# Row statistics for the first norm in the input-transpose phase, with row staging, loads and engine assignment reworked

A Trainium2 kernel in raw Bass, reviewed for correctness before it was run.

## The reference

~~~python
import math
import jax, jax.numpy as jnp
from jax import lax
import numpy as np
D_MODEL = 1024
BATCH = 1
SEQ = 1024
DEPTH = 1
DEC_BATCH = 8
DEC_SEQ = 8
PAST_LEN = 8192
PAGE_SIZE = 128
N_META = 16
SC_WIDTH = D_MODEL
SC_TAPS = 3
GDN_HEADS = 8
GDN_DK = 128
GDN_DV = 128
GDN_KEY = GDN_HEADS * GDN_DK
GDN_VAL = GDN_HEADS * GDN_DV
GDN_QKV = 2 * GDN_KEY + GDN_VAL
GDN_TAPS = 4
GDN_CHUNK = 64
D_FF = 2816
IN_COLS = 3 * SC_WIDTH + GDN_QKV + 2 * GDN_HEADS + GDN_VAL + 2 * D_MODEL
EPS = 1e-6
L2_EPS = 1e-6
kernel_name = 'macaron_gated_shortconv_deltanet_step'
def rmsnorm(x, g):
    xf = x.astype(jnp.float32)
    y = xf * lax.rsqrt(jnp.mean(xf * xf, axis=-1, keepdims=True) + EPS)
    return (y * g.astype(jnp.float32)).astype(x.dtype)
def l2norm(x):
    return x * lax.rsqrt(jnp.sum(x * x, axis=-1, keepdims=True) + L2_EPS)
def swiglu(x, w_gate, w_up, w_down):
    return (jax.nn.silu(x @ w_gate) * (x @ w_up)) @ w_down
def causal_dwconv(x, buf, w):
    taps = w.shape[0]
    l = x.shape[1]
    xp = jnp.concatenate([buf.astype(x.dtype), x], axis=1)
    y = xp[:, 0:l] * w[0]
    for j in range(1, taps):
        y = y + xp[:, j:j + l] * w[j]
    return y, xp[:, l:]
def split_columns(proj):
    sizes = (SC_WIDTH, SC_WIDTH, SC_WIDTH, GDN_QKV, GDN_HEADS, GDN_HEADS, GDN_VAL, D_MODEL, D_MODEL)
    offs = np.cumsum(sizes)[:-1].tolist()
    return jnp.split(proj, offs, axis=-1)
def gdn_chunked(q, k, v, log_a, beta, s0, chunk):
    b, l, h, dk = q.shape
    dv = v.shape[-1]
    n = l // chunk
    def blk(t):
        t = t.reshape((b, n, chunk, h) + t.shape[3:])
        return jnp.moveaxis(t, 3, 2)
    q, k, v, log_a, beta = blk(q), blk(k), blk(v), blk(log_a), blk(beta)
    g = jnp.cumsum(log_a, axis=-1)
    diff = g[..., :, None] - g[..., None, :]
    idx = jnp.arange(chunk)
    strict = idx[:, None] > idx[None, :]
    incl = idx[:, None] >= idx[None, :]
    dec_strict = jnp.exp(jnp.where(strict, diff, -jnp.inf))
    dec_incl = jnp.exp(jnp.where(incl, diff, -jnp.inf))
    a_kk = beta[..., :, None] * jnp.einsum('bnhid,bnhjd->bnhij', k, k) * dec_strict
    rhs = jnp.concatenate([beta[..., None] * v, (beta * jnp.exp(g))[..., None] * k], axis=-1)
    sol = lax.linalg.triangular_solve(a_kk, rhs, left_side=True, lower=True, unit_diagonal=True)
    u, w = sol[..., :dv], sol[..., dv:]
    a_qk = jnp.einsum('bnhid,bnhjd->bnhij', q, k) * dec_incl
    q_dec = q * jnp.exp(g)[..., None]
    g_last = g[..., -1]
    k_dec = k * jnp.exp(g_last[..., None] - g)[..., None]
    def step(s, xs):
        u_c, w_c, aqk_c, qd_c, kd_c, gl_c = xs
        nu = u_c - jnp.einsum('bhcd,bhde->bhce', w_c, s)
        o = jnp.einsum('bhcd,bhde->bhce', qd_c, s) + jnp.einsum('bhij,bhje->bhie', aqk_c, nu)
        s = jnp.exp(gl_c)[..., None, None] * s + jnp.einsum('bhcd,bhce->bhde', kd_c, nu)
        return s, o
    xs = tuple(jnp.moveaxis(t, 1, 0) for t in (u, w, a_qk, q_dec, k_dec, g_last))
    s_fin, o = lax.scan(step, s0, xs)
    o = jnp.transpose(o, (1, 0, 3, 2, 4)).reshape(b, l, h, dv)
    return o, s_fin
def gdn_mixer(qkv_pre, a_raw, b_raw, z, conv_buf, s0, conv_w, a_log, dt_bias, norm_g, segments):
    bsz, l, _ = qkv_pre.shape
    f32 = jnp.float32
    qkv, conv_buf = causal_dwconv(qkv_pre, conv_buf, conv_w)
    qkv = jax.nn.silu(qkv).astype(f32)
    q, k, v = jnp.split(qkv, [GDN_KEY, 2 * GDN_KEY], axis=-1)
    q = l2norm(q.reshape(bsz, l, GDN_HEADS, GDN_DK)) * (GDN_DK ** -0.5)
    k = l2norm(k.reshape(bsz, l, GDN_HEADS, GDN_DK))
    v = v.reshape(bsz, l, GDN_HEADS, GDN_DV)
    beta = jax.nn.sigmoid(b_raw.astype(f32))
    log_a = -jnp.exp(a_log.astype(f32)) * jax.nn.softplus(a_raw.astype(f32) + dt_bias.astype(f32))
    s = s0.astype(f32)
    outs = []
    start = 0
    for seg_len, chunk in segments:
        sl = slice(start, start + seg_len)
        o_seg, s = gdn_chunked(q[:, sl], k[:, sl], v[:, sl], log_a[:, sl], beta[:, sl], s, chunk)
        outs.append(o_seg)
        start += seg_len
    o = jnp.concatenate(outs, axis=1)
    zh = z.astype(f32).reshape(bsz, l, GDN_HEADS, GDN_DV)
    o = rmsnorm(o, norm_g) * jax.nn.silu(zh)
    return o.reshape(bsz, l, GDN_VAL).astype(qkv_pre.dtype), conv_buf, s.astype(s0.dtype)
def layer(x, sc_buf, gdn_buf, gdn_s, segments, w):
    (n_f1, f1_g, f1_u, f1_d, n_mix, w_in, sc_w, gc_w, a_log, dt_bias, g_norm,
     w_a, w_b, w_o, n_f2, f2_g, f2_u, f2_d) = w
    x = x + 0.5 * swiglu(rmsnorm(x, n_f1), f1_g, f1_u, f1_d)
    h = rmsnorm(x, n_mix)
    proj = h @ w_in
    sc_b, sc_c, sc_x, qkv_pre, a_raw, b_raw, z, gate_a, gate_b = split_columns(proj)
    conv_out, sc_buf = causal_dwconv(sc_c * sc_x, sc_buf, sc_w)
    y_a = sc_b * conv_out
    y_b, gdn_buf, gdn_s = gdn_mixer(qkv_pre, a_raw, b_raw, z, gdn_buf, gdn_s, gc_w,
                                    a_log, dt_bias, g_norm, segments)
    merged = jax.nn.sigmoid(gate_a) * (y_a @ w_a) + jax.nn.sigmoid(gate_b) * (y_b @ w_b)
    x = x + merged @ w_o
    x = x + 0.5 * swiglu(rmsnorm(x, n_f2), f2_g, f2_u, f2_d)
    return x, sc_buf, gdn_buf, gdn_s
def trunk(x, sc_bufs, gdn_bufs, gdn_states, segments, weights, norm_final):
    new_sc, new_gc, new_gs = [], [], []
    for i in range(DEPTH):
        x, sc, gc, gs = layer(x, sc_bufs[i], gdn_bufs[i], gdn_states[i], segments,
                              tuple(wt[i] for wt in weights))
        new_sc.append(sc)
        new_gc.append(gc)
        new_gs.append(gs)
    return rmsnorm(x, norm_final), jnp.stack(new_sc), jnp.stack(new_gc), jnp.stack(new_gs)
def setup_inputs(seed: int = 0) -> dict:
    key = jax.random.key(seed)
    ks = jax.random.split(key, 32)
    f32 = jnp.float32
    def nrm(k, shape, scale):
        return jax.random.normal(k, shape, f32) * scale
    def gain(k, shape):
        return 1.0 + 0.02 * jax.random.normal(k, shape, f32)
    dt = jnp.exp(jax.random.uniform(ks[14], (DEPTH, GDN_HEADS), f32, math.log(1e-3), math.log(1e-1)))
    dt_bias = dt + jnp.log(-jnp.expm1(-dt))
    a_log = jnp.log(jax.random.uniform(ks[13], (DEPTH, GDN_HEADS), f32, 1.0, 16.0))
    return {
        'x_prompt': nrm(ks[0], (BATCH, SEQ, D_MODEL), 1.0),
        'x_sample': nrm(ks[1], (DEC_BATCH, DEC_SEQ, D_MODEL), 1.0),
        'state_sconv': nrm(ks[2], (DEPTH, DEC_BATCH, SC_TAPS - 1, SC_WIDTH), 1.0),
        'state_gdn_conv': nrm(ks[3], (DEPTH, DEC_BATCH, GDN_TAPS - 1, GDN_QKV), 1.0),
        'state_gdn': nrm(ks[4], (DEPTH, DEC_BATCH, GDN_HEADS, GDN_DK, GDN_DV), 0.1),
        'meta_tokens': nrm(ks[5], (N_META, D_MODEL), 1.0),
        'norm_ffn1': gain(ks[6], (DEPTH, D_MODEL)),
        'ffn1_w_gate': nrm(ks[7], (DEPTH, D_MODEL, D_FF), D_MODEL ** -0.5),
        'ffn1_w_up': nrm(ks[8], (DEPTH, D_MODEL, D_FF), D_MODEL ** -0.5),
        'ffn1_w_down': nrm(ks[9], (DEPTH, D_FF, D_MODEL), D_FF ** -0.5),
        'norm_mix': gain(ks[10], (DEPTH, D_MODEL)),
        'w_in': nrm(ks[11], (DEPTH, D_MODEL, IN_COLS), D_MODEL ** -0.5),
        'sconv_w': nrm(ks[12], (DEPTH, SC_TAPS, SC_WIDTH), SC_TAPS ** -0.5),
        'gdn_conv_w': nrm(ks[15], (DEPTH, GDN_TAPS, GDN_QKV), GDN_TAPS ** -0.5),
        'gdn_a_log': a_log,
        'gdn_dt_bias': dt_bias,
        'gdn_norm': gain(ks[16], (DEPTH, GDN_DV)),
        'w_a_out': nrm(ks[17], (DEPTH, SC_WIDTH, D_MODEL), SC_WIDTH ** -0.5),
        'w_b_out': nrm(ks[18], (DEPTH, GDN_VAL, D_MODEL), GDN_VAL ** -0.5),
        'w_o': nrm(ks[19], (DEPTH, D_MODEL, D_MODEL), D_MODEL ** -0.5),
        'norm_ffn2': gain(ks[20], (DEPTH, D_MODEL)),
        'ffn2_w_gate': nrm(ks[21], (DEPTH, D_MODEL, D_FF), D_MODEL ** -0.5),
        'ffn2_w_up': nrm(ks[22], (DEPTH, D_MODEL, D_FF), D_MODEL ** -0.5),
        'ffn2_w_down': nrm(ks[23], (DEPTH, D_FF, D_MODEL), D_FF ** -0.5),
        'norm_final': gain(ks[24], (D_MODEL,)),
    }
def reference(x_prompt, x_sample, state_sconv, state_gdn_conv, state_gdn, meta_tokens,
              norm_ffn1, ffn1_w_gate, ffn1_w_up, ffn1_w_down, norm_mix, w_in, sconv_w,
              gdn_conv_w, gdn_a_log, gdn_dt_bias, gdn_norm, w_a_out, w_b_out, w_o,
              norm_ffn2, ffn2_w_gate, ffn2_w_up, ffn2_w_down, norm_final):
    weights = (norm_ffn1, ffn1_w_gate, ffn1_w_up, ffn1_w_down, norm_mix, w_in, sconv_w,
               gdn_conv_w, gdn_a_log, gdn_dt_bias, gdn_norm, w_a_out, w_b_out, w_o,
               norm_ffn2, ffn2_w_gate, ffn2_w_up, ffn2_w_down)
    bsz, seq = x_prompt.shape[0], x_prompt.shape[1]
    dt = x_prompt.dtype
    meta = jnp.broadcast_to(meta_tokens.astype(dt)[None], (bsz, N_META, D_MODEL))
    xp = jnp.concatenate([meta, x_prompt], axis=1)
    zero_sc = jnp.zeros((DEPTH, bsz, SC_TAPS - 1, SC_WIDTH), dt)
    zero_gc = jnp.zeros((DEPTH, bsz, GDN_TAPS - 1, GDN_QKV), dt)
    zero_gs = jnp.zeros((DEPTH, bsz, GDN_HEADS, GDN_DK, GDN_DV), dt)
    seg_prompt = ((N_META, N_META), (seq, GDN_CHUNK))
    yp, p_sc, p_gc, p_gs = trunk(xp, zero_sc, zero_gc, zero_gs, seg_prompt, weights, norm_final)
    y_prompt = yp[:, N_META:]
    dec_len = x_sample.shape[1]
    seg_sample = ((dec_len, dec_len),)
    y_sample, s_sc, s_gc, s_gs = trunk(x_sample, state_sconv, state_gdn_conv, state_gdn,
                                       seg_sample, weights, norm_final)
    return (y_prompt, y_sample, p_sc, p_gc, p_gs, s_sc, s_gc, s_gs)
_drawn_inputs = setup_inputs
def setup_inputs(seed=0):
    import zlib
    import numpy as np
    out = dict(_drawn_inputs(seed))
    spreads = {}
    factors = {'norm_ffn1': 4.212,
     'gdn_norm': 42.261,
     'norm_ffn2': 8.0,
     'norm_final': 22.963,
     'state_sconv': 3.15}
    for name, (base, spread) in spreads.items():
        noise = np.random.default_rng([zlib.crc32(name.encode()), seed]).standard_normal(out[name].shape)
        drawn = base * np.exp(spread * noise) if base else spread * noise
        out[name] = __import__('jax').numpy.asarray(drawn.astype(out[name].dtype))
    for name, factor in factors.items():
        out[name] = (out[name] * factor).astype(out[name].dtype)
    return out
~~~

## The kernel before

This version passed the check below.

Parts that the change does not touch are left out, as marked.

~~~python
from contextlib import ExitStack
import numpy as np
import concourse.bass as bass
from concourse import mybir
F32 = mybir.dt.float32
F32R = mybir.dt.float32r
ALU = mybir.AluOpType
ACT = mybir.ActivationFunctionType
P = 128
D = 1024
KC = D // P
FF = 2816
N_META = 16
SEQ = 1024
NS = 8
LS = 8
H = 8
PT = N_META + SEQ
T = PT + NS * LS
TH = T // 3
NB = 3
EPS = 1e-6
SC_T = 3
GC_T = 4
QKV = 3 * H * P
COL_B, COL_C, COL_X = 0, D, 2 * D
COL_QKV = 3 * D
COL_AB = COL_QKV + QKV
COL_Z = COL_AB + 2 * H
COL_GA = COL_Z + D
COL_GB = COL_GA + D
NT = T // P
TAIL = T - NT * P
NSEG = 1 + NS
PT_TAIL = PT - NT * P
LEVELS = 7
TAIL_LEVELS = 4
class Chain:
    def __init__(self, sem, base=0, turn=0, per=0):
        self.sem, self.base, self.turn, self.per, self.n = sem, base, turn, per, 0
    def link(self, eng, ins):
        ins.then_inc(self.sem, 1)
        self.n += 1
        eng.wait_ge(self.sem, self.turn * self.per + (self.base + self.n))
    def end(self):
        assert self.per in (0, self.n), (self.per, self.n)
        return self.base + self.n
class Scope:
    def __init__(self, nc, ctx, phase):
        self.nc, self.ctx, self.phase, self.sems = nc, ctx, phase, []
    def sb(self, name, shape, dt=F32):
        return self.ctx.enter_context(self.nc.sbuf_tensor(f"{self.phase}_{name}", shape, dt))
    def ps(self, name, shape):
        return self.ctx.enter_context(self.nc.psum_tensor(f"{self.phase}_{name}", shape, F32))
    def sem(self, name):
        handle = self.ctx.enter_context(self.nc.semaphore(f"{self.phase}_{name}"))
# ... lines 57 to 61 left out
    def clear(self):
        numbers = sorted(self.sems)
        while numbers:
            first = last = numbers.pop(0)
            while numbers and numbers[0] == last + 1:
                last = numbers.pop(0)
            self.nc.gpsimd.sem_clear(range(first, last + 1))
        self.nc.all_engine_barrier()
def third(b):
    return slice(b * TH, (b + 1) * TH)
class WeightStream:
    def __init__(self, s, slots):
        self.slots = slots
        self.raw = s.sb("w_raw", [P, slots, KC, P])
        self.hi = s.sb("w_hi", [P, slots, KC, P], F32R)
        self.lo = s.sb("w_lo", [P, slots, KC, P], F32R)
        self.raw_loaded = [s.sem(f"w_raw_loaded{k}") for k in range(slots)]
        self.raw_free = s.sem("w_raw_free")
        self.hi_done = s.sem("w_hi_done")
        self.lo_done = s.sem("w_lo_done")
        self.split_free = s.sem("w_split_free")
    def load(self, sp, i, per, j, src, shape=None):
        sp.wait_ge(self.raw_free, i * per + (j + 1))
        k = j % self.slots
        dst = self.raw[:, k, :, :]
        if shape is not None:
            dst = dst.rearrange("p k n -> p (k n)").rearrange("p (a b) -> p a b", a=shape)
        sp.dma_start(dst, src).then_inc(self.raw_loaded[k], 16)
    def split_hi(self, act, i, per, j):
        k = j % self.slots
        act.wait_ge(self.raw_loaded[k], i * (16 * per // self.slots) + 16 * (j // self.slots + 1))
        act.wait_ge(self.split_free, i * per + (j + 1))
        act.activation(self.hi[:, k, :, :], self.raw[:, k, :, :], ACT.Copy).then_inc(self.hi_done, 1)
    def split_lo(self, pool, i, per, j):
        k = j % self.slots
        pool.wait_ge(self.hi_done, i * per + (j + 1))
        pool.tensor_tensor(self.lo[:, k, :, :], self.raw[:, k, :, :], self.hi[:, k, :, :].bitcast(F32),
                           ALU.subtract).then_inc(self.lo_done, 1)
        pool.wait_ge(self.lo_done, i * per + (j + 1))
        pool.sem_inc(self.raw_free, 1)
    def credit_raw(self, pool):
        pool.sem_inc(self.raw_free, self.slots)
    def credit_split(self, pe):
        pe.sem_inc(self.split_free, self.slots - 1)
def three_passes(pe, out, w_hi, w_lo, x_hi, x_lo, first, last):
    pe.matmul(out, w_hi, x_hi, start=first, stop=False)
    pe.matmul(out, w_hi, x_lo, start=False, stop=False)
    return pe.matmul(out, w_lo, x_hi, start=False, stop=last)
def transpose_inputs(nc, c, x, rstd, ident, ones, eps, gains, taps, sc_hist, gc_hist):
    x_prompt, x_sample, meta = c["x_prompt"], c["x_sample"], c["meta_tokens"]
    state_sconv, state_gdn_conv = c["state_sconv"], c["state_gdn_conv"]
    with ExitStack() as ctx:
        s = Scope(nc, ctx, "tr")
        NJ = 9
        rows = s.sb("rows", [P, 3, D])
        hist = s.sb("hist", [P, QKV + D])
        sq = s.sb("sq", [P, 2, KC, P])
        ps = [s.ps(f"ps{k}", [P, 4, P]) for k in range(4)]
        sums = [s.ps(f"sums{k}", [P, 4, P]) for k in range(3)]
        rows_loaded = [s.sem(f"rows_loaded{k}") for k in range(3)]
        ident_loaded, hist_loaded, tables_loaded = s.sem("ident_loaded"), s.sem("hist_loaded"), s.sem("tables_loaded")
        turned = s.sem("turned")
        vec_out, act_out = s.sem("vec_out"), s.sem("act_out")
        squared, summed, logged = s.sem("squared"), s.sem("summed"), s.sem("logged")
        consts_set = s.sem("consts_set")
        NHIST = (QKV + D) // P
        tail_rows = N_META + NS * LS
        block = s.block()
        @block.sync
        def _(sp):
            sp.dma_start(ident[:], c["identity"]).then_inc(ident_loaded, 16)
            for j in range(NJ):
                if j >= 3:
                    sp.wait_ge(turned, 2 * (j - 2))
                if j < 8:
                    sp.dma_start(rows[:, j % 3, :], x_prompt[0, j * P:(j + 1) * P, :]).then_inc(rows_loaded[j % 3], 16)
                else:
                    sp.dma_start(rows[0:N_META, j % 3, :], meta).then_inc(rows_loaded[j % 3], 16)
                    sp.dma_start(rows[N_META:tail_rows, j % 3, :],
                                 x_sample.rearrange("b t d -> (b t) d")).then_inc(rows_loaded[j % 3], 16)
            sp.dma_start(hist[0:NS * (GC_T - 1), 0:QKV],
                         state_gdn_conv[0].rearrange("s t c -> (s t) c")).then_inc(hist_loaded, 16)
            sp.dma_start(hist[0:NS * (SC_T - 1), QKV:QKV + D],
                         state_sconv[0].rearrange("s t c -> (s t) c")).then_inc(hist_loaded, 16)
            sp.dma_start(gains[:, :, :], c["gains"].rearrange("p (a k) -> p a k", a=4)).then_inc(tables_loaded, 16)
            sp.dma_start(taps[:, :], c["taps"]).then_inc(tables_loaded, 16)
            sp.wait_ge(tables_loaded, 32)
        @block.tensor
        def _(pe):
            def tile_sums(j):
                n = P if j < 8 else tail_rows
                pe.wait_ge(consts_set, 2)
                pe.wait_ge(squared, j + 1)
                for k in range(KC):
                    mm = pe.matmul(sums[j // 4][:, j % 4, 0:n], ones[:, :], sq[:, j % 2, k, 0:n], start=(k == 0), stop=(k == KC - 1))
                mm.then_inc(summed, 1)
            pe.wait_ge(ident_loaded, 16)
            for j in range(NJ):
                n = P if j < 8 else tail_rows
                pe.wait_ge(rows_loaded[j % 3], 16 * (j // 3 + 1) + (16 if j == 8 else 0))
                for hf in range(2):
                    q = 2 * j + hf
                    if q >= 4:
                        pe.wait_ge(vec_out if hf == 0 else act_out, (q - 4) // 2 + 1)
                    for c in range(4):
                        k = 4 * hf + c
                        mm = pe.transpose(ps[q % 4][:, c, 0:n], rows[0:n, j % 3, k * P:(k + 1) * P], ident[0:n, 0:n])
                    mm.then_inc(turned, 1)
                if j:
                    tile_sums(j - 1)
            tile_sums(NJ - 1)
            pe.wait_ge(hist_loaded, 32)
            for g in range(NHIST // 4):
                q = 2 * NJ + g
                pe.wait_ge(vec_out if q % 2 == 0 else act_out, (q - 4) // 2 + 1)
                n = NS * (GC_T - 1) if g < 6 else NS * (SC_T - 1)
                for c in range(4):
                    k = 4 * g + c
                    mm = pe.transpose(ps[q % 4][:, c, 0:n], hist[0:n, k * P:(k + 1) * P], ident[0:n, 0:n])
                mm.then_inc(turned, 1)
        def copies(eng, odd, done):
            copy = eng.copy if odd else eng.tensor_copy
            for q in range(odd, 2 * NJ + NHIST // 4, 2):
                eng.wait_ge(turned, q + 1)
                b = ps[q % 4]
                if q < 2 * NJ:
                    j, k = q // 2, 4 * (q % 2)
                    if j < 8:
                        copy(x[:, k:k + 4, N_META + j * P:N_META + (j + 1) * P], b[:, :, :]).then_inc(done, 1)
                    else:
                        copy(x[:, k:k + 4, 0:N_META], b[:, :, 0:N_META])
                        copy(x[:, k:k + 4, PT:T], b[:, :, N_META:tail_rows]).then_inc(done, 1)
                elif q < 2 * NJ + 6:
                    g = q - 2 * NJ
                    copy(gc_hist[:, 4 * g:4 * g + 4, :], b[:, :, 0:NS * (GC_T - 1)]).then_inc(done, 1)
                else:
                    g = q - 2 * NJ - 6
                    copy(sc_hist[:, 4 * g:4 * g + 4, :], b[:, :, 0:NS * (SC_T - 1)]).then_inc(done, 1)
        @block.vector
        def _(dve):
            dve.memset(ones[:, :], 1.0).then_inc(consts_set, 1)
            dve.memset(eps[:, :], EPS).then_inc(consts_set, 1)
            copies(dve, 0, vec_out)
        @block.gpsimd
        def _(pool):
            for j in range(NJ):
                pool.wait_ge(vec_out, j + 1)
                pool.wait_ge(act_out, j + 1)
                if j >= 2:
                    pool.wait_ge(summed, j - 1)
                if j < 8:
                    cols = x[:, :, N_META + j * P:N_META + (j + 1) * P]
                    pool.tensor_tensor(sq[:, j % 2, :, :], cols, cols, ALU.mult).then_inc(squared, 1)
                else:
                    pool.tensor_tensor(sq[:, j % 2, :, 0:N_META], x[:, :, 0:N_META], x[:, :, 0:N_META], ALU.mult)
                    pool.tensor_tensor(sq[:, j % 2, :, N_META:tail_rows], x[:, :, PT:T], x[:, :, PT:T],
                                       ALU.mult).then_inc(squared, 1)
        @block.scalar
        def _(act):
            copies(act, 1, act_out)
            act.wait_ge(consts_set, 2)
            act.wait_ge(summed, NJ)
            log = {"func": ACT.Ln, "bias": eps[:, 0:1], "scale": 1.0 / D}
            for g in range(2):
                at = N_META + 4 * P * g
                act.activation(rstd[:, at:at + 4 * P], sums[g][:, :, :].rearrange("p a b -> p (a b)"), **log)
            act.activation(rstd[:, 0:N_META], sums[2][:, 0, 0:N_META], **log)
            act.activation(rstd[:, PT:T], sums[2][:, 0, N_META:tail_rows], **log).then_inc(logged, 1)
            act.wait_ge(logged, 1)
            act.activation(rstd[:, :], rstd[:, :], ACT.Exp, scale=-0.5)
class NextNorm:
    def __init__(self, s, rstd, ones, eps_col, sq):
        self.rstd, self.ones, self.eps_col, self.sq = rstd, ones, eps_col, sq
        self.squared = s.sem("nrm_squared")
        self.added = s.sem("nrm_added")
        self.summed = s.sem("nrm_summed")
        self.logged = s.sem("nrm_logged")
        self.factor = s.sem("nrm_factor")
    def clear(self, pool):
        pool.memset(self.rstd[:, :], 0.0).then_inc(self.added, NB)
    def square(self, act, x_part, i, per, n):
        act.wait_ge(self.added, i * per + (n + 1))
        act.activation(self.sq[:, third(n % NB)], x_part, ACT.Square).then_inc(self.squared, 1)
    def add(self, pool, i, per, n):
        pool.wait_ge(self.squared, i * per + (n + 1))
        pool.wait_ge(self.added, i * per + (n + 1))
        part = third(n % NB)
        pool.tensor_tensor(self.rstd[:, part], self.rstd[:, part], self.sq[:, part], ALU.add).then_inc(self.added, 1)
    def square_part(self, act, x_part, b, c):
        act.wait_ge(self.added, NB + max(KC * b + c - 1, 0))
        act.activation(self.sq[:, c % 2, third(b)], x_part, ACT.Square).then_inc(self.squared, 1)
    def add_part(self, pool, b, c):
        pool.wait_ge(self.squared, KC * b + c + 1)
        part = third(b)
        pool.wait_ge(self.added, NB + KC * b + c)
        pool.tensor_tensor(self.rstd[:, part], self.rstd[:, part], self.sq[:, c % 2, part], ALU.add).then_inc(self.added, 1)
    def sum_part(self, pe, out, b):
        pe.wait_ge(self.added, NB + KC * (b + 1))
        if b:
            pe.wait_ge(self.logged, b)
        pe.matmul(out, self.ones, self.rstd[:, third(b)], start=True, stop=True).then_inc(self.summed, 1)
    def sum(self, pe, out, b):
        pe.wait_ge(self.added, NB * KC + b + 1)
        pe.matmul(out, self.ones, self.rstd[:, third(b)], start=True, stop=True).then_inc(self.summed, 1)
    def factors(self, act, ps):
        for b in range(NB):
            act.wait_ge(self.summed, b + 1)
            act.activation(self.rstd[:, third(b)], ps(b), ACT.Ln, bias=self.eps_col, scale=1.0 / D).then_inc(self.logged, 1)
        for b in range(NB):
            act.wait_ge(self.logged, b + 1)
            act.activation(self.rstd[:, third(b)], self.rstd[:, third(b)], ACT.Exp, scale=-0.5).then_inc(self.factor, 1)
class GroupStream:
    RAW, UNITS = 3, 6
    def __init__(self, s):
# ... lines 276 to 280 left out
        self.lo_done = s.sem("w_lo_done")
    def load(self, sp, i, g, u, src, rows=False):
        n = self.UNITS * g + u
        if n >= self.RAW:
# ... lines 285 to 297 left out
def ffn(nc, name, x, rstd, gains, g_at, ones, eps_col, w_gate, w_up, w_down):
    GROUPS = FF // (2 * P)
    GU, DN, USES = 12, 24, 6
    with ExitStack() as ctx:
# ... lines 302 to 309 left out
        sum_bank = s.ps("sum_bank", [P, 512])
        nrm = NextNorm(s, rstd, ones, eps_col, hid)
        bank_free = [s.sem(f"bank_free{k}") for k in range(6)]
        h_scaled, h_hi_done, h_ready = s.sem("h_scaled"), s.sem("h_hi_done"), s.sem("h_ready")
# ... lines 314 to 325 left out
        def _(sp):
# ... lines 327 to 337 left out
            down(0, GROUPS - 1)
        @block.gpsimd
        def _(pool):
            for u in range(4):
# ... lines 342 to 410 left out
        def _(act):
# ... lines 412 to 437 left out
            act.wait_ge(h_ready, KC)
            group(0, 0, True)
            with act.Fori(0, GROUPS - 2) as i:
                group(i, 1, True)
            group(0, GROUPS - 1, False)
            act.wait_ge(mid_ready, 6 * GROUPS)
# ... lines 444 to 482 left out
def final_output(nc, x, rstd, gains, g_at, ident, y_prompt, y_sample):
    with ExitStack() as ctx:
        s = Scope(nc, ctx, "fin")
        y = s.sb("y", [P, KC, T])
        rows = s.sb("rows", [P, 3, D])
        bank = [s.ps(f"bank{k}", [P, 512]) for k in range(6)]
        scaled, turned = s.sem("scaled"), s.sem("turned")
        vec_out, act_out, stored = s.sem("vec_out"), s.sem("act_out"), [s.sem(f"stored{k}") for k in range(3)]
        block = s.block()
        NJ = 9
        @block.tensor
        def _(pe):
            for q in range(2 * NJ):
                j, k = q // 2, 4 * (q % 2)
                n = P if j < 8 else NS * LS
                if q < 2:
                    pe.wait_ge(scaled, 4 * (q + 1))
                if q >= 6:
                    pe.wait_ge(vec_out if q % 2 == 0 else act_out, (q - 6) // 2 + 1)
                for c in range(4):
                    mm = pe.transpose(bank[q % 6][0:n, c * P:(c + 1) * P],
                                      y[:, k + c, N_META + j * P:N_META + j * P + n], ident[:, :])
                mm.then_inc(turned, 1)
        def copies(eng, odd, done):
            copy = eng.copy if odd else eng.tensor_copy
            for q in range(odd, 2 * NJ, 2):
                j = q // 2
                n = P if j < 8 else NS * LS
                eng.wait_ge(turned, q + 1)
                if j >= 3:
                    eng.wait_ge(stored[j % 3], 16 * (j // 3))
                copy(rows[0:n, j % 3, 512 * odd:512 * odd + 512], bank[q % 6][0:n, :]).then_inc(done, 1)
        @block.scalar
        def _(act):
            copies(act, 1, act_out)
        @block.vector
        def _(dve):
            for k in range(KC):
                dve.scalar_tensor_tensor(y[:, k, :], x[:, k, :], gains[:, g_at, k:k + 1], rstd[:, :],
                                         ALU.mult, ALU.mult).then_inc(scaled, 1)
            copies(dve, 0, vec_out)
        @block.sync
        def _(sp):
            for j in range(NJ):
                sp.wait_ge(vec_out, j + 1)
                sp.wait_ge(act_out, j + 1)
                if j < 8:
                    sp.dma_start(y_prompt[0, j * P:(j + 1) * P, :], rows[:, j % 3, :]).then_inc(stored[j % 3], 16)
                else:
                    sp.dma_start(y_sample.rearrange("b t d -> (b t) d"),
                                 rows[0:NS * LS, j % 3, :]).then_inc(stored[j % 3], 16)
            for k in range(3):
                sp.wait_ge(stored[k], 16 * (NJ // 3))
def input_projections(nc, x, rstd, gains, w_in, sc_taps, gc_taps, sc_hist, gc_hist, sc_tail, gc_tail,
                      ab_rows, scratch):
    GP, SPD = GC_T - 1, SC_T - 1
    GL = GP + PT + NS * (GP + LS)
    SL = SPD + PT + NS * (SPD + LS)
    with ExitStack() as ctx:
# ... lines 542 to 559 left out
        NBLK = 72
        cols = lambda n0, i: w_in[:, bass.ds(n0 + i * P, P)].rearrange("(k p) n -> p k n", p=P)
        @block.sync
        def _(sp):
            for k in range(3):
                sp.sem_inc(stored[k], 16)
            def loads(loop, i, ahead):
                starts = ((COL_B, COL_C, COL_X), (COL_QKV, COL_QKV + D, COL_QKV + 2 * D), (COL_Z, COL_GA, COL_GB))
                for j in range(3):
                    w.load(sp, i, 3, 24 * loop + 3 * ahead + j, cols(starts[loop][j] + ahead * P, i))
            def store_y(i):
                sp.wait_ge(y_ready, i + 2)
# ... lines 572 to 583 left out
            for loop, store in enumerate((store_y, store_qkv, store_gates)):
# ... lines 585 to 589 left out
                else:
                    w.load(sp, 0, 3, NBLK, cols(COL_AB, 0))
                store(KC - 1)
            for k in range(3):
                sp.wait_ge(stored[k], 16 * (1 + (3 if k == 0 else 2) * KC))
        @block.gpsimd
        def _(pool):
            w.credit_raw(pool)
# ... lines 598 to 631 left out
        def _(act):
# ... lines 633 to 650 left out
            with act.Fori(0, H) as i:
                def silu(j):
                    act.wait_ge(conv_done, i * 3 + (j + 1 + 3))
                    act.wait_ge(stored[j], i * 16 + (16 + (16 * KC if j == 0 else 0)))
                    act.activation(out[:, j, 0:PT], conv[:, j, 0:PT], ACT.Silu)
                    act.activation(out[:, j, PT:T].rearrange("p (s l) -> p s l", l=LS),
                                   conv[:, j, GP + PT:GL].rearrange("p (s l) -> p s l", l=GP + LS)[:, :, 0:LS],
                                   ACT.Silu).then_inc(silu_done, 1)
                for j in range(3):
# ... lines 660 to 662 left out
                    for b in range(NB):
# ... lines 664 to 666 left out
                        else:
                            act.copy(pre[:, j, GP + 2 * TH:GP + PT], src[:, 0:PT - 2 * TH])
                            act.copy(pre[:, j, GP + PT:GL].rearrange("p (s l) -> p s l", l=GP + LS)[:, :, GP:],
                                     src[:, PT - 2 * TH:TH].rearrange("p (s l) -> p s l", l=LS)).then_inc(bank_free[b], 1)
                    if j:
                        silu(j - 1)
# ... lines 673 to 690 left out
        def _(dve):
# ... lines 692 to 705 left out
            cx = pre[:, 0, GP - SPD:GP - SPD + SL]
            cx_sample = cx[:, SPD + PT:SL].rearrange("p (s l) -> p s l", l=SPD + LS)
            with dve.Fori(0, KC) as i:
                ch = Chain(vec, 0, i, 6)
# ... lines 710 to 712 left out
                for b in range(NB):
# ... lines 714 to 718 left out
                    else:
                        dve.tensor_tensor(cx[:, SPD + 2 * TH:SPD + PT], bank[b][:, 0:PT - 2 * TH],
                                          conv[:, 2, 2 * TH:PT], ALU.mult)
                        dve.tensor_tensor(cx_sample[:, :, SPD:], bank[b][:, PT - 2 * TH:TH].rearrange("p (s l) -> p s l", l=LS),
                                          conv[:, 2, PT:T].rearrange("p (s l) -> p s l", l=LS),
                                          ALU.mult).then_inc(bank_free[b], 1)
                dve.wait_ge(bank_free[2], i * 3 + 4)
                W = SL - SPD
                ch.link(dve, dve.tensor_scalar(conv[:, 0, 0:W], cx[:, 0:W], sc_w[:, 0:1], None, ALU.mult))
                for t in range(1, SC_T):
                    ch.link(dve, dve.scalar_tensor_tensor(conv[:, 0, 0:W], cx[:, t:t + W], sc_w[:, t:t + 1],
                                                          conv[:, 0, 0:W], ALU.mult, ALU.add))
                dve.tensor_copy(sc_tail[:, bass.ds(i, 1), 0:SPD].rearrange("p o t -> p (o t)"), cx[:, PT:PT + SPD])
                ch.link(dve, dve.tensor_copy(sc_tail[:, bass.ds(i, 1), SPD:].rearrange("p o (s t) -> p (o s) t", t=SPD),
                                             cx_sample[:, :, LS:]))
                dve.wait_ge(stored[0], i * 16 + 16)
                ch.link(dve, dve.tensor_tensor(out[:, 0, 0:PT], conv[:, 0, 0:PT], conv[:, 1, 0:PT], ALU.mult))
                dve.tensor_tensor(out[:, 0, PT:T].rearrange("p (s l) -> p s l", l=LS),
                                  conv[:, 0, SPD + PT:SL].rearrange("p (s l) -> p s l", l=SPD + LS)[:, :, 0:LS],
                                  conv[:, 1, PT:T].rearrange("p (s l) -> p s l", l=LS), ALU.mult).then_inc(y_ready, 1)
                ch.end()
            base = ch.per * KC
            with dve.Fori(0, H) as i:
# ... lines 742 to 744 left out
                for j in range(3):
                    row = pre[:, j, :]
                    row_sample = pre[:, j, GP + PT:GL].rearrange("p (s l) -> p s l", l=GP + LS)
                    dve.wait_ge(conv_done, i * 3 + (j + 3))
                    dve.tensor_copy(row_sample[:, :, 0:GP],
# ... lines 750 to 753 left out
                    W = GL - GP
# ... lines 755 to 758 left out
                    tail = gc_tail[:, bass.ds(i + j * H, 1), :]
                    dve.tensor_copy(tail[:, :, 0:GP].rearrange("p o t -> p (o t)"), row[:, PT:PT + GP])
                    dve.tensor_copy(tail[:, :, GP:].rearrange("p o (s t) -> p (o s) t", t=GP),
                                    row_sample[:, :, LS:]).then_inc(conv_done, 1)
# ... lines 763 to 772 left out
class Units:
    def __init__(self, s, label, order, banks):
# ... lines 775 to 779 left out
        self.use = {name: sum(b == bank for _, b in order[:k]) for k, (name, bank) in enumerate(order)}
        self.done = s.sem(f"{label}_done")
        self.free = [s.sem(f"{label}_bank{k}_free") for k in range(len(banks))]
    def ps(self, name):
# ... lines 784 to 786 left out
    def wait_bank(self, pe, h, name):
        b = self.order[self.at[name]][1]
        pe.wait_ge(self.free[b], h * self.bank_per[b] + (self.use[name] + 1))
    def wait_done(self, eng, h, name):
        eng.wait_ge(self.done, h * self.per + (self.at[name] + 1))
    def wait_read(self, eng, h, name):
        b = self.order[self.at[name]][1]
        eng.wait_ge(self.free[b], h * self.bank_per[b] + (self.use[name] + 2))
CONST_COLS = {}
_at = 0
# ... lines 797 to 800 left out
CONST_W = _at
# ... lines 802 to 817 left out
GROUPS_OF_TILES = ((0, 4), (4, 4), (8, 1))
def delta_rule(nc, ones, ident, eps_col, consts_in, head_params, g_norm, ab_rows, state_in, scratch, prompt_state,
               sample_state):
    with ExitStack() as ctx:
# ... lines 822 to 859 left out
        SPREAD = TAIL + LS
# ... lines 861 to 880 left out
        A = Units(s, "a", [(n, k % 4) for k, n in enumerate(a_names)], [s.ps(f"a_bank{k}", [P, 512]) for k in range(4)])
        N = Units(s, "n", [(f"{name}{g}", 0) for name in ("dec", "sq", "sk") for g in range(3)], [s.ps("n_bank", [P, 512])])
# ... lines 883 to 893 left out
        TURN = sorted(starts("a", a_steps) + starts("b", b_steps)
# ... lines 895 to 902 left out
        B = Units(s, "b", b_order, [s.ps(f"b_bank{k}", [P, 512]) for k in range(3)])
# ... lines 904 to 915 left out
        def tile(t):
            return slice(t * P, min(t * P + P, T))
        def rows(t):
            return P if t < NT else TAIL
        def span(buf, g):
# ... lines 921 to 940 left out
        def _(sp):
# ... lines 942 to 973 left out
            sp.wait_ge(st_stored, 32 * (1 + H))
        def heads(eng, stages):
            def turn(heads_of):
                for _, stage, step in TURN:
# ... lines 978 to 1054 left out
        def _(pe):
# ... lines 1056 to 1075 left out
            def per_tile(h, name, g, product, parts=1):
                A.wait_bank(pe, h, f"{name}{g}")
                t0, n = GROUPS_OF_TILES[g]
                for t in range(t0, t0 + n):
                    r = rows(t)
                    at = (t - t0) * P // parts
                    mm = product(A.ps(f"{name}{g}")[0:r, at:at + r // parts], t)
                mm.then_inc(A.done, 1)
            def turned(h, name, g, src):
                A.wait_bank(pe, h, f"{name}{g}")
                t0, n = GROUPS_OF_TILES[g]
                for t in range(t0, t0 + n):
                    mm = pe.transpose(A.ps(f"{name}{g}")[0:rows(t), (t - t0) * P:(t - t0 + 1) * P], src[:, tile(t)], ident[:, :])
                mm.then_inc(A.done, 1)
            def running_sums(h, units, unit, g, full_w, tail_w, tail_rows):
                units.wait_bank(pe, h, f"{unit}{g}")
                n = P if g < 2 else tail_rows
                cols = span(lu, g).shape[1]
                pe.matmul(units.ps(f"{unit}{g}")[0:n, 0:cols], full_w if g < 2 else tail_w, span(lu, g),
                          start=True, stop=True).then_inc(units.done, 1)
            def stage_n(step, h, p):
                name, _, g = step
# ... lines 1098 to 1100 left out
                elif name in ("sq", "sk"):
                    r = int(name == "sk")
                    pe.wait_ge(sq_ready, h * 2 + (r + 1))
                    N.wait_bank(pe, h, f"{name}{g}")
                    pe.matmul(N.ps(f"{name}{g}")[:, 0:TH], ones, sq[:, r, third(g)], start=True, stop=True).then_inc(N.done, 1)
            def stage_a(step, h, p):
                name, k, g = step
# ... lines 1108 to 1153 left out
            def stage_b(step, h, p):
                name, t, _ = step
                kn, xi, qdp, aq, kd = k_tail[p], x_tail[p], qd[p], aqk[p], kdec[p]
                if name == "ks":
# ... lines 1158 to 1166 left out
                    B.wait_bank(pe, h, f"ks{t}")
                    pe.matmul(B.ps(f"ks{t}")[:, 0:P], w_t[p][:, tile(t)], state[:, 0, :], start=True, stop=True).then_inc(B.done, 1)
                    B.wait_bank(pe, h, f"o{t}")
                    pe.matmul(B.ps(f"o{t}")[:, 0:P], state[:, 0, :], qdp[:, tile(t)], start=True, stop=False)
                elif name == "ds":
                    B.wait_read(pe, h, f"ks{t}")
                    pe.matmul(B.ps(f"ds{t}")[:, 2 * P:3 * P], kd[:, t, :], nu[:, :], start=True, stop=True).then_inc(B.done, 1)
                    pe.matmul(B.ps(f"o{t}")[:, 0:P], nu[:, :], aq[:, tile(t)], start=False, stop=True).then_inc(B.done, 1)
                elif name == "tail1":
                    pe.wait_ge(st_loaded, h * 16 + 16)
# ... lines 1177 to 1179 left out
                    for r in range(NSEG):
                        mm = pe.matmul(B.ps("ks8")[0:TAIL, 0:P], k_seg[:, r, :], state[:, r, :], start=(r == 0), stop=(r == NSEG - 1))
                    mm.then_inc(B.done, 1)
                elif name == "tail2":
                    B.wait_bank(pe, h, "ot8")
                    for r in range(NSEG):
                        pe.matmul(B.ps("ot8")[0:TAIL, 0:P], q_seg[:, r, :], state[:, r, :], start=(r == 0), stop=False)
                    B.wait_read(pe, h, "ks8")
                    pe.matmul(B.ps("nu8")[0:TAIL, 2 * P:3 * P], xi[:, :], resid[:, :], start=True, stop=True).then_inc(B.done, 1)
                elif name == "tail3":
                    B.wait_read(pe, h, "nu8")
                    pe.matmul(B.ps("ot8")[0:TAIL, 0:P], aq[0:TAIL, tile(NT)], nu[0:TAIL, :], start=False, stop=True).then_inc(B.done, 1)
                elif name == "tail4":
                    B.wait_read(pe, h, "ot8")
                    pe.transpose(B.ps("o8")[:, P:P + TAIL], o_tok[:, :], ident[0:TAIL, 0:TAIL]).then_inc(B.done, 1)
                    pe.wait_ge(nu_seg_ready, h + 1)
                    for u in range(3):
                        B.wait_bank(pe, h, f"ds8_{u}")
                        pe.matmul(B.ps(f"ds8_{u}")[:, 0:3 * P], kd[0:TAIL, NT, :],
                                  nu_seg[:, 3 * u:3 * u + 3, :].rearrange("p a b -> p (a b)"), start=True, stop=True).then_inc(B.done, 1)
                elif name == "out2":
                    pe.wait_ge(o_sq_ready, h + 1)
                    for b in range(NB):
                        B.wait_bank(pe, h, f"on{b}")
                        pe.matmul(B.ps(f"on{b}")[:, 0:TH], ones, o_sq[:, third(b)], start=True, stop=True).then_inc(B.done, 1)
            heads(pe, {"n": stage_n, "a": stage_a, "b": stage_b})
        @block.scalar
        def _(act):
# ... lines 1208 to 1212 left out
            act.wait_ge(prep_act, 3)
            act.activation(raw[3], raw[3], ACT.Ln, bias=ones[0:2 * H, 0:1]).then_inc(prep_act, 1)
            act.wait_ge(prep_pe, 2)
            for r in (1, 2):
# ... lines 1217 to 1219 left out
            def stage_n(step, h, p):
                name, _, g = step
                if name == "square":
                    if g == 0:
                        act.wait_ge(qk_loaded, h * 32 + 32)
                    act.activation(sq[:, g, :], (q, k_raw)[g][:, :], ACT.Square).then_inc(sq_ready, 1)
                elif name == "dec":
                    N.wait_done(act, h, f"dec{g}")
                    act.activation(span(dec, g), psum(N, f"dec{g}", g), ACT.Exp).then_inc(N.sem(f"dec{g}"), 1)
                elif name in ("sq", "sk"):
                    r = int(name == "sk")
                    N.wait_done(act, h, f"{name}{g}")
                    act.activation(sq[:, r, third(g)], N.ps(f"{name}{g}")[:, 0:TH], ACT.Ln, bias=eps_col).then_inc(N.sem(f"{name}{g}"), 1)
                    if r and g == NB - 1:
                        N.wait_read(act, h, f"{name}{g}")
                        for rr in range(2):
                            act.activation(sq[:, rr, :], sq[:, rr, :], ACT.Exp, scale=-0.5).then_inc(factor, 1)
            def stage_a(step, h, p):
                name, k, g = step
# ... lines 1239 to 1280 left out
        def _(dve):
# ... lines 1282 to 1306 left out
            def stage_a(step, h, p):
                name, k, g = step
                if name == "scale":
# ... lines 1310 to 1315 left out
                    dve.wait_ge(factor, h * 2 + 2)
                    dve.tensor_tensor(k_t[:, :], k_raw[:, :], sq[:, 1, :], ALU.mult).then_inc(qk_ready, 1)
                elif name == "kk":
                    dve.wait_ge(bdec_ready, h + 1)
# ... lines 1320 to 1338 left out
                elif name == "zero":
                    dve.wait_ge(bk_ready, h * LEVELS + 1)
                    b0 = bk[:, 0, :]
                    dve.tensor_tensor(full(x_inv), over_tiles(ident[:, :]), full(b0), ALU.subtract)
                    dve.tensor_tensor(tail(x_inv), ident[0:TAIL, 0:TAIL], tail(b0), ALU.subtract).then_inc(x_started, 1)
                    for gg in range(3):
                        t0, n = GROUPS_OF_TILES[gg]
# ... lines 1346 to 1368 left out
            def stage_b(step, h, p):
# ... lines 1370 to 1395 left out
                elif name == "tail4":
                    B.wait_done(dve, h, "ot8")
                    last = eg[p][:, NT * P + PT_TAIL - 1:T:LS]
                    dve.tensor_tensor(st_out[:, :, :], state[:, :, :], per_row(last), ALU.mult).then_inc(st_scaled, 1)
                    dve.wait_ge(st_scaled, h + 1)
                    for u in range(3):
# ... lines 1402 to 1412 left out
            heads(dve, {"n": lambda step, h, p: None, "a": stage_a, "b": stage_b})
def merge_outputs(nc, x, rstd, ones, eps_col, ident, w_a, w_b, w_o, scratch, sc_tail, gc_tail, prompt_sconv, sample_sconv, prompt_gconv,
                  sample_gconv):
    with ExitStack() as ctx:
# ... lines 1417 to 1535 left out
        def _(act):
            w.split_hi(act, 0, 2, 0)
            for n, (which, c) in enumerate(jobs):
# ... lines 1539 to 1541 left out
                rows = (gc_tail if which == "gc" else sc_tail).shape[2]
                act.copy(t_rows[0:rows, n % 2, :], bank[6 + n % 2][0:rows, :]).then_inc(t_copied, 1)
                act.wait_ge(t_copied, n + 1)
                g = (GC_T if which == "gc" else SC_T) - 1
# ... lines 1546 to 1609 left out
def build(nc, c, out):
    scratch = {}
    for name, shape in (("y_a", (KC, P, T)), ("y_b", (H, P, T)), ("qkv", (3, H, P, T)), ("z", (H, P, T)),
                        ("sig_a", (KC, P, T)), ("sig_b", (KC, P, T))):
        scratch[name] = nc.dram_tensor(f"scratch_{name}", shape, F32, kind="Internal").ap()
    with ExitStack() as ctx:
# ... lines 1616 to 1628 left out
        with nc.sbuf_tensor("rstd_1", [P, T], F32) as rstd:
# ... lines 1630 to 1637 left out
        with nc.sbuf_tensor("rstd_2", [P, T], F32) as rstd:
# ... lines 1639 to 1643 left out
OUTPUTS = {
# ... lines 1645 to 1664 left out
def kernel(**inputs):
# ... lines 1666 to 1669 left out
    for name, a in laid_out(inputs).items():
        arrays[f"in_{name}"] = np.ascontiguousarray(a)
        args[name] = nc.dram_tensor(f"in_{name}", a.shape, F32, kind="ExternalInput").ap()
    outs = {n: nc.dram_tensor(f"out_{n}", shape, F32, kind="ExternalOutput").ap() for n, shape in OUTPUTS.items()}
# ... lines 1674 to 1677 left out
~~~

## The change

The input phase loads token rows, transposes them into the feature-major `x`, and prepares the reciprocal root-mean-square factors for the first norm. The new version takes each row's sum of squares on the Scalar engine, straight from the token-major rows with `accum_out`. One small matmul per tile, with the broadcast `row_sum` column as the stationary operand and the identity as the moving one, then spreads the sums over all partitions. This removes the GpSimd squaring and the eight ones-matmuls per tile. Nine row slots let every load be issued at once.

~~~diff
--- before.py
+++ after.py
@@ -112,14 +112,15 @@
     state_sconv, state_gdn_conv = c["state_sconv"], c["state_gdn_conv"]
     with ExitStack() as ctx:
         s = Scope(nc, ctx, "tr")
         NJ = 9
-        rows = s.sb("rows", [P, 3, D])
+        rows = s.sb("rows", [P, 9, D])
+        row_sq = s.sb("row_sq", [P, 2, D])
+        row_sum = s.sb("row_sum", [P, 9])
         hist = s.sb("hist", [P, QKV + D])
-        sq = s.sb("sq", [P, 2, KC, P])
         ps = [s.ps(f"ps{k}", [P, 4, P]) for k in range(4)]
         sums = [s.ps(f"sums{k}", [P, 4, P]) for k in range(3)]
-        rows_loaded = [s.sem(f"rows_loaded{k}") for k in range(3)]
+        rows_loaded = [s.sem(f"rows_loaded{k}") for k in range(9)]
         ident_loaded, hist_loaded, tables_loaded = s.sem("ident_loaded"), s.sem("hist_loaded"), s.sem("tables_loaded")
         turned = s.sem("turned")
         vec_out, act_out = s.sem("vec_out"), s.sem("act_out")
         squared, summed, logged = s.sem("squared"), s.sem("summed"), s.sem("logged")
@@ -130,16 +131,14 @@
         @block.sync
         def _(sp):
             sp.dma_start(ident[:], c["identity"]).then_inc(ident_loaded, 16)
             for j in range(NJ):
-                if j >= 3:
-                    sp.wait_ge(turned, 2 * (j - 2))
                 if j < 8:
-                    sp.dma_start(rows[:, j % 3, :], x_prompt[0, j * P:(j + 1) * P, :]).then_inc(rows_loaded[j % 3], 16)
+                    sp.dma_start(rows[:, j, :], x_prompt[0, j * P:(j + 1) * P, :]).then_inc(rows_loaded[j], 16)
                 else:
-                    sp.dma_start(rows[0:N_META, j % 3, :], meta).then_inc(rows_loaded[j % 3], 16)
-                    sp.dma_start(rows[N_META:tail_rows, j % 3, :],
-                                 x_sample.rearrange("b t d -> (b t) d")).then_inc(rows_loaded[j % 3], 16)
+                    sp.dma_start(rows[0:N_META, j, :], meta).then_inc(rows_loaded[j], 16)
+                    sp.dma_start(rows[N_META:tail_rows, j, :],
+                                 x_sample.rearrange("b t d -> (b t) d")).then_inc(rows_loaded[j], 16)
             sp.dma_start(hist[0:NS * (GC_T - 1), 0:QKV],
                          state_gdn_conv[0].rearrange("s t c -> (s t) c")).then_inc(hist_loaded, 16)
             sp.dma_start(hist[0:NS * (SC_T - 1), QKV:QKV + D],
                          state_sconv[0].rearrange("s t c -> (s t) c")).then_inc(hist_loaded, 16)
@@ -149,24 +148,22 @@
         @block.tensor
         def _(pe):
             def tile_sums(j):
                 n = P if j < 8 else tail_rows
-                pe.wait_ge(consts_set, 2)
                 pe.wait_ge(squared, j + 1)
-                for k in range(KC):
-                    mm = pe.matmul(sums[j // 4][:, j % 4, 0:n], ones[:, :], sq[:, j % 2, k, 0:n], start=(k == 0), stop=(k == KC - 1))
-                mm.then_inc(summed, 1)
+                pe.matmul(sums[j // 4][:, j % 4, 0:n], row_sum[0:n, j:j + 1].broadcast_to([n, P]), ident[0:n, 0:n],
+                          start=True, stop=True).then_inc(summed, 1)
             pe.wait_ge(ident_loaded, 16)
             for j in range(NJ):
                 n = P if j < 8 else tail_rows
-                pe.wait_ge(rows_loaded[j % 3], 16 * (j // 3 + 1) + (16 if j == 8 else 0))
+                pe.wait_ge(rows_loaded[j], 32 if j == 8 else 16)
                 for hf in range(2):
                     q = 2 * j + hf
                     if q >= 4:
                         pe.wait_ge(vec_out if hf == 0 else act_out, (q - 4) // 2 + 1)
                     for c in range(4):
                         k = 4 * hf + c
-                        mm = pe.transpose(ps[q % 4][:, c, 0:n], rows[0:n, j % 3, k * P:(k + 1) * P], ident[0:n, 0:n])
+                        mm = pe.transpose(ps[q % 4][:, c, 0:n], rows[0:n, j, k * P:(k + 1) * P], ident[0:n, 0:n])
                     mm.then_inc(turned, 1)
                 if j:
                     tile_sums(j - 1)
             tile_sums(NJ - 1)
@@ -178,11 +175,11 @@
                 for c in range(4):
                     k = 4 * g + c
                     mm = pe.transpose(ps[q % 4][:, c, 0:n], hist[0:n, k * P:(k + 1) * P], ident[0:n, 0:n])
                 mm.then_inc(turned, 1)
-        def copies(eng, odd, done):
+        def copies(eng, odd, done, first, last):
             copy = eng.copy if odd else eng.tensor_copy
-            for q in range(odd, 2 * NJ + NHIST // 4, 2):
+            for q in range(first + odd, last, 2):
                 eng.wait_ge(turned, q + 1)
                 b = ps[q % 4]
                 if q < 2 * NJ:
                     j, k = q // 2, 4 * (q % 2)
@@ -200,26 +197,20 @@
         @block.vector
         def _(dve):
             dve.memset(ones[:, :], 1.0).then_inc(consts_set, 1)
             dve.memset(eps[:, :], EPS).then_inc(consts_set, 1)
-            copies(dve, 0, vec_out)
-        @block.gpsimd
-        def _(pool):
-            for j in range(NJ):
-                pool.wait_ge(vec_out, j + 1)
-                pool.wait_ge(act_out, j + 1)
-                if j >= 2:
-                    pool.wait_ge(summed, j - 1)
-                if j < 8:
-                    cols = x[:, :, N_META + j * P:N_META + (j + 1) * P]
-                    pool.tensor_tensor(sq[:, j % 2, :, :], cols, cols, ALU.mult).then_inc(squared, 1)
-                else:
-                    pool.tensor_tensor(sq[:, j % 2, :, 0:N_META], x[:, :, 0:N_META], x[:, :, 0:N_META], ALU.mult)
-                    pool.tensor_tensor(sq[:, j % 2, :, N_META:tail_rows], x[:, :, PT:T], x[:, :, PT:T],
-                                       ALU.mult).then_inc(squared, 1)
+            copies(dve, 0, vec_out, 0, 2 * NJ + NHIST // 4)
         @block.scalar
         def _(act):
-            copies(act, 1, act_out)
+            for j in range(NJ):
+                n = P if j < 8 else tail_rows
+                act.wait_ge(rows_loaded[j], 32 if j == 8 else 16)
+                if j >= 2:
+                    act.wait_ge(squared, j - 1)
+                act.activation(row_sq[0:n, j % 2, :], rows[0:n, j, :], ACT.Square,
+                               accum_out=row_sum[0:n, j:j + 1]).then_inc(squared, 1)
+                copies(act, 1, act_out, 2 * j, 2 * j + 2)
+            copies(act, 1, act_out, 2 * NJ, 2 * NJ + NHIST // 4)
             act.wait_ge(consts_set, 2)
             act.wait_ge(summed, NJ)
             log = {"func": ACT.Ln, "bias": eps[:, 0:1], "scale": 1.0 / D}
             for g in range(2):
~~~

## The check

The check is the build for the chip, then a run in the instruction-level simulator with its race detector on. The run must end, and the outputs must be finite and agree with the reference within bounds. The ways it can end:

A. it passes
B. a data race: two accesses to the same memory (SBUF, PSUM or DRAM) that nothing orders, a PSUM bank conflict among them
C. a semaphore race: a wait that different increments can meet, or an increment or clear that is not ordered with a wait and can change what the wait sees
D. deadlock or hang: instructions wait on each other for ever, whether the build finds the cycle, the simulator stops, or the run times out
E. NaN or inf turns up in an output or on the way
F. wrong values: finite, but they differ from the reference by more than the check allows
G. a read of memory that was never written or still holds another tile's data, or an access out of bounds
H. the build refuses the kernel: no space, an operand or instruction that the hardware rules do not allow, or a check of the builder such as low-precision accumulation
I. the chip stops the program with an error

## The review, before the run

**The new matmul (least trusted).** `row_sum[0:n, j:j+1].broadcast_to([n, P])` is the stationary operand with K = n and M = 128, and `ident[0:n, 0:n]` is the moving operand with N = n.
- The output is out[p, m] = sum over k of row_sum[k]·ident[k, m] = row_sum[m] on every partition p. This has the same shape and meaning as the old ones-matmul result.
- All operands are fp32, and each product is by 1 or 0, so nothing is lost beyond the fp32 path.
- A step-0 free dimension on a stationary operand is the one new operand form. The Trainium skill's TensorE page gives a column-step limit only for fast weight load. That limit excludes fp32, and zero lies inside its range anyway.
- For tile 8, n = 16 + 64 = 80. Only rows 0..79 are loaded, squared and read, so unwritten partitions stay out of the contraction.

**`row_sum`.** ACT writes column j through `accum_out`, and the same instruction carries `.then_inc(squared, 1)`. PE reads column j after `pe.wait_ge(squared, j + 1)`. Columns are disjoint 4-byte words, so later writes do not touch the one being read. The result relies on `accum_out` overwriting its destination, since no memset precedes it. That is the ordinary meaning of an accumulator output.

**`row_sq`.** It has two slots and nobody reads it. Tile j rewrites the slot of j−2 after `act.wait_ge(squared, j - 1)`, which is exactly the count once tile j−2 has finished.

**`rows`.** Each of the nine slots is written once and never reused, so dropping the `turned` wait in the sync block is right. `rows_loaded[j]` gets 16, and `rows_loaded[8]` gets 32 from two DMAs. PE and ACT both wait with `32 if j == 8 else 16`, which is the full total, so no partial count can satisfy the wait.

**Deadlock.**
- ACT for tile j squares, then copies q = 2j+1, which needs `turned` ≥ 2j+2. PE reaches that count after both halves of tile j.
- Those halves need `act_out` ≥ j−1 and `vec_out` ≥ j−1, from tile j−2.
- Before tile j, PE runs `tile_sums(j-2)`, which needs `squared` ≥ j−1. ACT issues square j−2 before copy j−2, and it needs only rows plus earlier squares and copies.
- After tile j, PE asks for `squared` ≥ j. Square j−1 depends on copy j−2 and on loads, all earlier. There is no cycle.

**Copy ranges.** ACT runs `range(2j+1, 2j+2, 2)`, one q per tile, then `range(19, 26, 2)`. Together these are the odd q from 1 to 25, as before. DVE keeps even q from 0 to 24. The `act_out` and `vec_out` totals that PE waits on, including the history groups, are unchanged.

**PSUM.** `ps` takes four banks and `sums` three. Each sums column is now a complete one-matmul group with `start=True, stop=True`. Later starts in that bank clear bits and not data, as the old code also relied on. ACT reads only after `summed` reaches NJ = 9, and nine increments are issued.

**Constants.** PE no longer reads `ones`, so losing its `consts_set` wait is safe. ACT still waits for 2 before using `eps`. `ident` is covered by `ident_loaded` at the start of the PE stream.

**GpSimd.** Its section is gone from this block. `final_output` also has a block without one. The old GpSimd stream ended before the history copies, so the semaphore clear already had to rely on the block's closing synchronisation.

**Space.** Per partition, `rows` is 36 KiB, `row_sq` 8 KiB, `hist` 16 KiB and `x` about 34.5 KiB. With the small tables this is far below the roughly 208 KiB usable. Six extra semaphores bring this phase's list from 13 to 19.

**Numerics.** The fp32 Square and fp32 running sum over 1024 values cost about 1e-6 relative. Column placement in `sums[j // 4][:, j % 4, ...]` matches the unchanged Ln reads, including the 0:16 and 16:80 split of the tail.

Chances: A 90%, B 2%, C 1%, D 1%, E 1%, F 1%, G 1%, H 3%, I 0%.

Forecast: A

## The result

The version passed the check. It also gave the right result on a Trainium2 chip.

## Which parts matter

Each of these was run through the same check:

- the change without its part at lines 134 to 141 (from `if j >= 3:`) of the kernel before: failed with a data race ("RaceCondition: Single-core race (core 0) / WRITE(tr_rows) without proper synchronization with prior op READ(tr_rows) which is Activation instruction #1, but this WRITE is only synchronized with Activation instructions through #0. The current op is SDMA packets on HWDGE queue of SP (qSPDynamicHW) engines 0,1,2,3,4,5,6,7,8,9,10,11,12,13,14,15 (#4 on engine 0). / Prior Instruction I-265 : ACT Activation wait:S[tr_rows_loaded0]>=16 out=[dt.float32@tr_row_sq_set:[[2048, 128], [1, 1024]], dt.float32@tr_row_sum_set:[[9, 128], [1, 1]]] in=[dt.float32@tr_rows_set")

## Why

**Row staging.** In the kernel before, PE was the only reader of `rows`, so `sp.wait_ge(turned, 2 * (j - 2))` was enough before a slot was loaded again. The change adds a second reader on ACT: `act.activation(row_sq[0:n, j % 2, :], rows[0:n, j, :], ACT.Square, ...)`. `turned` counts half-tiles that PE has transposed and says nothing about that read.

The new version gives each tile its own slot. Every slot is filled once and nothing overwrites a reader's data.

The run with the old load lines put back decides this. It failed with "WRITE(tr_rows) without proper synchronization with prior op READ(tr_rows) which is Activation instruction #1". In that mix only trip j = 0 waits on `tr_rows_loaded0`, so the prior read is the Square of tile 0. The sync stream issues identity, j = 0, 1, 2, 3, so "#4 on engine 0", counted from zero, fits the load of j = 3 into slot 0. Its wait, `turned` ≥ 2, covers both transposed halves of tile 0 and no Square.

That mix would also never raise `rows_loaded[3]`, on which PE and ACT wait. The race was reported first, so the hang is not shown.

**Loads.** `rows_loaded[j]` belongs to one tile. Both readers wait for 16, or for 32 on tile 8, which has two DMAs. A wait of 16 there could be met by partial counts of both loads, with either or both unfinished (not run).

**Order on ACT.** Square j stands before copy j. After tile 1, PE has raised `turned` to 4 and runs `tile_sums(0)`, which needs `squared` ≥ 1. ACT issued Square 0 before copy q = 1, so the wait is met.

Suppose all odd copies came first and the squares after them. In PE's stream `tile_sums(0)` stands before tile 2. In ACT's stream copy q = 5 stands before Square 0. PE would wait for `squared` while ACT waited for `turned` ≥ 6, which only tile 2 gives: a deadlock (not run).

**`row_sum` and `row_sq`.** PE reads column j after `pe.wait_ge(squared, j + 1)`, and the increment sits on the instruction that writes the column. `row_sq` slots are rewritten after `act.wait_ge(squared, j - 1)`, when tile j−2 is finished. The effect of removing that wait is not run.

**The matmul.** out[p, m] sums row_sum[k]·ident[k, m], so every partition receives row_sum[m]. Both operands stop at n, which is 80 for tile 8. Letting the contraction run to 128 would bring in unwritten `row_sum` partitions (not run).

**Accumulator output.** `row_sum` has no memset before it. Adding onto unwritten memory would have been a read of memory that was never written, and carrying a total from tile to tile would have given wrong sums. The pass rules out both.

**Not settled.** Only the load lines were tested by being put back. That each of the other waits is needed rests on counting; the passing run shows only that together they are enough for the check. The speed of the new form is not shown.

## On a chip

A simulator pass alone would leave open how silicon takes the step-0 stationary operand from `broadcast_to` and whether the accumulator output is visible to PE in time. The Trainium skill's page "VectorE: DVE Perf Modes" reports a ScalarE accumulator output read stale by a following operation with no semaphore between; here the code puts `squared` between writer and reader. The version also gave the right result on a Trainium2 chip, which answers the first point for the inputs of that run. One right run does not prove the second, which rests on the semaphore.

## The review in hindsight

The forecast was right. The deciding steps were the counts: `turned`, `act_out`, `vec_out` and `squared` followed tile by tile for the new ACT order, and the odd q from 1 to 25 shown to be covered once each.

The place named as least trusted, the broadcast stationary operand, held in the simulator and on the chip. The algebra for it and the limit to n rows were correct.

One point was left thin. "Each of the nine slots is written once and never reused, so dropping the `turned` wait in the sync block is right" is true, and the review goes on to check ACT's wait on the loads, but it does not say what ACT's new read of `rows` means for the old wait. With three slots the old wait would no longer have been enough, as the run with the old load lines showed. With no wait left before a load, the nine slots are needed for correctness, not only for issuing the loads early.

The case for `accum_out` overwriting its destination rested on "the ordinary meaning of an accumulator output" and quoted nothing. The run bore it out.

## What to carry to other kernels

When a change gives a staged buffer a reader on another engine, recheck every wait that frees its slots: a wait that counts only the old reader does not by itself cover the new one. For example, add a wait on the new reader beside the old one, or give each load its own slot. Judge the slot count and the load waits together, because one may be safe only with the other. Where several DMAs are in flight, keep one semaphore per slot and wait for its full total, as the Trainium skill's page "DMA: Bandwidth & Descriptors" advises.
